# A change to a kernel

A Trainium2 kernel in Tile for eight cores. Each change is traced through the code before it is run; then its result is given, and at the end why.

## The inputs

From the reference program:

~~~python
D_MODEL = 1024
BATCH = 1
SEQ = 1024
DEPTH = 2
CHUNK = 64
NORM_EPS = 1e-6
A_HEAD_DIM = 64
A_WIDTH = D_MODEL // 2
A_HEADS = A_WIDTH // A_HEAD_DIM
A_DECAY_LORA = 64
A_ICLR_LORA = 64
A_VRES_LORA = 32
A_GATE_LORA = 128
A_GN_EPS = 64e-5
B_HEAD_DIM = 128
B_WIDTH = D_MODEL // 2
B_HEADS = B_WIDTH // B_HEAD_DIM
B_CONV = 4
EVEN_IN = 3 * A_WIDTH + 4 * B_WIDTH + 2 * B_HEADS
MIX_WIDTH = A_WIDTH + B_WIDTH
C_HEAD_DIM = 64
C_HEADS = D_MODEL // C_HEAD_DIM
C_WIDTH = C_HEADS * C_HEAD_DIM
C_WINDOW_CHUNKS = 8
C_MAX_REL = 256
D_FF = 4 * D_MODEL
PLE_DIM = 256
N_EVEN = (DEPTH + 1) // 2
N_ODD = DEPTH // 2
kernel_name = 'hybrid_rwkv7_gdn_chunkattn_trunk'
~~~

The reference program's inputs, by name, type and shape, before any split over the cores:

~~~text
x: bfloat16 [1, 1024, 1024]
p: bfloat16 [2, 1, 1024, 256]
norm_mix_g: bfloat16 [2, 1024]
norm_ffn_g: bfloat16 [2, 1024]
even_w_in: bfloat16 [1, 1024, 3592]
rwkv_mu_proj: bfloat16 [1, 3, 512]
rwkv_mu_lora: bfloat16 [1, 3, 1024]
rwkv_w0: bfloat16 [1, 512]
rwkv_w1: bfloat16 [1, 1024, 64]
rwkv_w2: bfloat16 [1, 64, 512]
rwkv_a0: bfloat16 [1, 512]
rwkv_a1: bfloat16 [1, 1024, 64]
rwkv_a2: bfloat16 [1, 64, 512]
rwkv_g1: bfloat16 [1, 1024, 128]
rwkv_g2: bfloat16 [1, 128, 512]
rwkv_k_k: bfloat16 [1, 512]
rwkv_k_a: bfloat16 [1, 512]
rwkv_r_k: bfloat16 [1, 8, 64]
rwkv_ln_g: bfloat16 [1, 512]
rwkv_ln_b: bfloat16 [1, 512]
rwkv_v_mu: bfloat16 [0, 1024]
rwkv_v0: bfloat16 [0, 512]
rwkv_v1: bfloat16 [0, 1024, 32]
rwkv_v2: bfloat16 [0, 32, 512]
gdn_conv_w: bfloat16 [1, 4, 1536]
gdn_a_log: bfloat16 [1, 4]
gdn_dt_bias: bfloat16 [1, 4]
gdn_norm_g: bfloat16 [1, 128]
even_w_out: bfloat16 [1, 1024, 1024]
attn_w_qkv: bfloat16 [1, 1024, 3072]
attn_q_g: bfloat16 [1, 64]
attn_k_g: bfloat16 [1, 64]
attn_rel_bias: bfloat16 [1, 16, 513]
attn_w_out: bfloat16 [1, 1024, 1024]
mlp_w1: bfloat16 [2, 1024, 4096]
mlp_w2: bfloat16 [2, 4096, 1024]
ple_w_proj: bfloat16 [2, 256, 1024]
ple_norm_g: bfloat16 [2, 1024]
ple_w_gate: bfloat16 [2, 1024, 1024]
~~~

## The kernel

This version passes the check below. Parts that the changes do not touch are left out, as marked.

~~~python
import math
import numpy as np
import concourse.bass as bass
from concourse import mybir
AF = mybir.ActivationFunctionType
ALU = mybir.AluOpType
AX = mybir.AxisListType
BF = mybir.dt.bfloat16
FH = mybir.dt.float16
F32 = mybir.dt.float32
FR = mybir.dt.float32r
ALL = [list(range(8))]
# ... lines 13 to 48 left out
class Emit:
# ... lines 50 to 88 left out
    def rms_rows(self, pool, x, gB, out, nm):
        nc = self.nc
        junk = pool.tile([128, 1024], BF, name="junk", tag="junk")
        ssq = pool.tile([128, 1], F32, name="ssq" + nm)
        nc.scalar.activation(junk[:], x, AF.Square, accum_out=ssq[:])
        rs = pool.tile([128, 1], F32, name="rs" + nm)
        nc.vector.tensor_scalar(rs[:], ssq[:], 1.0 / 1024, 1e-6, op0=ALU.mult, op1=ALU.add)
        nc.gpsimd.tensor_tensor(rs[:], rs[:], self.mhalf[:, 0:1], op=ALU.pow)
# ... lines 97 to 105 left out
    def setup(self):
# ... lines 107 to 127 left out
        self.phalf = cp.tile([128, 8], F32, name="phalf")
        nc.vector.memset(self.phalf[:], 0.5)
# ... lines 130 to 142 left out
    def load_a(self, pa):
# ... lines 144 to 152 left out
        x = ins["x"][0].rearrange("(c two p) d -> c p two d", p=128, two=2)
# ... lines 154 to 196 left out
        for i, nm in enumerate(("rwkv_w0", "rwkv_a0")):
            ld(out=wa0[:, :, i * 64:i * 64 + 64], in_=ins[nm][0:1, :].unsqueeze(1).to_broadcast([1, 4, 64]))
# ... lines 199 to 228 left out
    def front(self, pa, K, C, R):
# ... lines 230 to 243 left out
        ssq = pa.tile([128, 8], F32, name="ssq")
# ... lines 245 to 248 left out
        def square(c):
            junk = pa.tile([128, 1024], BF, name="junk", tag="junk", bufs=1)
            A.activation(junk[:], xt(c), AF.Square, accum_out=ssq[:, c:c + 1])
        def rsq(c):
            V.tensor_scalar(rs[:, c:c + 1], ssq[:, c:c + 1], 1.0 / 1024, 1e-6, op0=ALU.mult, op1=ALU.add)
            G.tensor_tensor(rs[:, c:c + 1], rs[:, c:c + 1], self.mhalf[:, 0:1], op=ALU.pow)
# ... lines 255 to 290 left out
        g0b = g0[:].unsqueeze(1).to_broadcast([128, 3, 8])
# ... lines 292 to 294 left out
        for i, (a, b) in enumerate(((0, 64), (64, 128), (128, 256))):
            for dst, sc, eng in ((la, gmv, G), (lb, gmu, V)):
                eng.tensor_tensor(dst[:, :, a:b], lw[:, :, a:b], sc[:, i, :].unsqueeze(2).to_broadcast([128, 8, b - a]), op=ALU.mult)
# ... lines 298 to 307 left out
        V.tensor_scalar(mf[:, 2:4], self.mup[:], -1.0, 1.0, op0=ALU.mult, op1=ALU.add)
# ... lines 309 to 335 left out
        V.tensor_scalar(hm[:, 128:256], tg[:], 0.5, 0.5, op0=ALU.mult, op1=ALU.add)
        hid = self.hid = B.tile([128, 8, 256], FH, name="hid")
        with tc.collective(replica_groups=ALL, shared_outs=[hid[:]], sems=1) as cc:
            (recv,) = cc.sems
            inc = cc.remote_dma_broadcast_einops(hid[:], hm[:], remote_sem=recv, repeat="R p f -> S p R f")
            cc.wait_inc(recv, inc, acquire=[hid[:]])
# ... lines 342 to 353 left out
        def conv(i, hf):
# ... lines 355 to 363 left out
            V.scalar_tensor_tensor(st[:, hf * 512:hf * 512 + 512], th[0:n, :], 1.0, ps[0:n, :], op0=ALU.add, op1=ALU.mult)
# ... lines 365 to 377 left out
        bc = lambda t: t[:].unsqueeze(1).to_broadcast([128, 8, 64])
        tt = lambda o, a, b, op: V.tensor_tensor(o, a, b, op=op)
        t1 = R.tile([128, 8, 64], FH, name="t1")
        tt(t1[:], k, bc(self.kkB), ALU.mult)
        sq = R.tile([128, 8, 64], F32, name="sq", tag="f2", bufs=2)
# ... lines 383 to 385 left out
        rn = R.tile([128, 8], F32, name="rn")
        V.tensor_reduce(rn[:], sq[:], axis=AX.X, op=ALU.add)
        V.tensor_scalar(rn[:], rn[:], 1e-6, None, op0=ALU.add)
        G.tensor_tensor(rn[:], rn[:], self.mhalf[:, 0:8], op=ALU.pow)
# ... lines 390 to 392 left out
        kah = R.tile([128, 64], F32, name="kah")
        V.tensor_scalar(kah[:], self.kaB[:], 0.5, None, op0=ALU.mult)
        kam = R.tile([128, 64], F32, name="kam")
        V.tensor_scalar(kam[:], self.kaB[:], -0.5, 1.0, op0=ALU.mult, op1=ALU.add)
# ... lines 397 to 401 left out
        kk = R.tile([128, 8, 64], FH, name="kk")
        tt(kk[:], t1[:], rn[:].unsqueeze(2).to_broadcast([128, 8, 64]), ALU.mult)
# ... lines 404 to 420 left out
        sgw = R.tile([128, 8, 128], F32, name="sgw")
        for h in range(2):
            A.activation(sgw[:, h * 4:h * 4 + 4, :].rearrange("p c j -> p (c j)"), psw[h][:], AF.Tanh, scale=0.5)
        sg = R.tile([128, 8, 64], FR, name="sg")
        V.tensor_scalar(sg[:], sgw[:, :, 0:64], 0.5, 0.5, op0=ALU.mult, op1=ALU.add)
# ... lines 426 to 434 left out
        aa = R.tile([128, 8, 64], FH, name="aa")
        V.tensor_scalar(aa[:], tha, 0.5, 0.5, op0=ALU.mult, op1=ALU.add)
        bb = self.bb = R.tile([128, 8, 64], FH, name="bb")
        tt(bb[:], kk[:], aa[:], ALU.mult)
        eG, eGn, eX, eS = [R.tile([128, 8, 64], F32, name=f"e{n}") for n in "GNXS"]
# ... lines 440 to 452 left out
        V.tensor_scalar(y[:], ba[:, :, 1], al32[:, 1:2], None, op0=ALU.add)
# ... lines 454 to 464 left out
        At = R.tile([128, 8, 64], FR, name="At")
        V.scalar_tensor_tensor(At[:], kk[:], -1.0, eX[:], op0=ALU.mult, op1=ALU.mult)
        Bt = R.tile([128, 8, 64], FR, name="Bt")
        tt(Bt[:], bb[:], eGn[:], ALU.mult)
        t2 = R.tile([128, 8, 64], F32, name="t2", tag="f2", bufs=2)
        tt(t2[:], tha, bc(kah), ALU.mult)
        tt(t2[:], t2[:], bc(kam), ALU.add)
        k2 = self.k2 = R.tile([128, 8, 64], FH, name="k2")
        tt(k2[:], t2[:], k, ALU.mult)
        Kt = R.tile([128, 8, 64], FR, name="Kt")
        tt(Kt[:], k2[:], eGn[:], ALU.mult)
        Rt = R.tile([128, 8, 64], FR, name="Rt")
# ... lines 477 to 483 left out
        def inner_t(c):
# ... lines 485 to 487 left out
            BTs[c] = R.tile([64, 512], FR, name="BT", tag="BT", bufs=4)
# ... lines 489 to 511 left out
        V.tensor_scalar(be[:], be[:], 0.5, 0.5, op0=ALU.mult, op1=ALU.add)
# ... lines 513 to 516 left out
        V.scalar_tensor_tensor(g[:], y[:], 0.0, ny[:], op0=ALU.max, op1=ALU.add)
# ... lines 518 to 564 left out
        V.tensor_tensor(self.Ds[:], Dm[:], self.lt16.unsqueeze(1).to_broadcast([128, 8, 128]), op=ALU.mult)
# ... lines 566 to 574 left out
        G.tensor_tensor(self.diagD[:], self.id16[0:64, 0:64].unsqueeze(1).to_broadcast([64, 16, 64]), D[:].unsqueeze(2).to_broadcast([64, 16, 64]), op=ALU.mult)
# ... lines 576 to 581 left out
    def invert(self, C, AT, nm, act):
# ... lines 583 to 586 left out
        nc.vector.tensor_tensor(TT, AT, self.m1.unsqueeze(1).to_broadcast([128, 8, 128]), op=ALU.mult)
        nc.vector.tensor_tensor(TT, TT, self.id16.unsqueeze(1).to_broadcast([128, 8, 128]), op=ALU.add)
# ... lines 589 to 593 left out
        for i, b in enumerate((2, 4, 8, 16, 32)):
            nb = 128 // (2 * b)
            Z = zs[i]
            v4 = lambda t, h: t.rearrange("p c (n two b) -> p c n two b", two=2, b=b)[:, :, :, h, :]
# ... lines 598 to 602 left out
            nc.vector.tensor_tensor(v4(Z, 0), pv(ps), self.zm[i].rearrange("p (n b) -> p n b", b=b).unsqueeze(1).to_broadcast([128, 8, nb, b]), op=ALU.mult)
# ... lines 604 to 620 left out
            else:
                nc.vector.tensor_tensor(v4(TT, 1), v4(TT, 1), pv(pa), op=ALU.add)
            yield None
        yield TT
    def rwkv_mid(self, C, TT):
# ... lines 626 to 635 left out
        for h in range(2):
# ... lines 637 to 640 left out
            nc.vector.tensor_tensor(MT[:, h * 8:h * 8 + 8, :], self.diagD[:, h * 8:h * 8 + 8, :], ps[0:64, :].rearrange("p (c j) -> p c j", c=8), op=ALU.add)
# ... lines 642 to 645 left out
            nc.vector.tensor_tensor(QT[:, h * 4:h * 4 + 4, :], self.R16[:, h * 4:h * 4 + 4, :], ps[0:64, :].rearrange("p (c j) -> p c j", c=4), op=ALU.add)
# ... lines 647 to 668 left out
            self.py = self.psc.tile([128, 64], F32, name="py", tag="py", bufs=2)
# ... lines 670 to 675 left out
    def post_prep(self, C):
        nc = self.nc
        B = self.B
        bc = lambda t: t[:].unsqueeze(1).to_broadcast([128, 8, 64])
# ... lines 680 to 683 left out
        nc.vector.tensor_reduce(bs[:], bon[:], axis=AX.X, op=ALU.add)
# ... lines 685 to 688 left out
        nc.gpsimd.tensor_tensor(bv[:], self.V, bs[:].unsqueeze(2).to_broadcast([128, 8, 64]), op=ALU.mult)
        self.SG = sg = B.tile([128, 8, 64], F32, name="sgate")
        nc.vector.scalar_tensor_tensor(sg[:], self.tgate[:], 1.0, self.gate, op0=ALU.add, op1=ALU.mult)
# ... lines 692 to 694 left out
        nc.gpsimd.tensor_tensor(bv[:], bv[:], bc(self.lnbB), op=ALU.add)
# ... lines 696 to 700 left out
    def rwkv_out(self, C, h, dst):
# ... lines 702 to 709 left out
        nc.vector.tensor_scalar(vr[:], vr[:], 0.0, 64e-5, op0=ALU.max, op1=ALU.add)
        nc.gpsimd.tensor_tensor(vr[:], vr[:], self.mhalf[:, 0:4], op=ALU.pow)
# ... lines 712 to 721 left out
        nc.vector.tensor_tensor(dst[:, cs, :], self.Y[:, cs, :], self.BV[:, cs, :], op=ALU.add)
# ... lines 723 to 735 left out
    def gdn_rows(self, K, C):
# ... lines 737 to 739 left out
        b3 = lambda a, n: a.unsqueeze(2).to_broadcast([128, 8, n])
# ... lines 741 to 768 left out
        nc.vector.tensor_tensor(Dm[:], Dm[:], self.le16.unsqueeze(1).to_broadcast([128, 8, 128]), op=ALU.mult)
# ... lines 770 to 777 left out
        for e in range(2):
            nc.gpsimd.tensor_tensor(dG[:].rearrange("p (c e) t -> p c e t", e=2)[:, :, e, :], self.id16.unsqueeze(1).to_broadcast([128, 8, 128]), b3(E[:, 16 + e * 8:24 + e * 8], 128), op=ALU.mult)
            yield
    def gdn_mid(self, C, TT):
        nc = self.nc
        self.UW = UW = C.tile([128, 8, 192], FH, name="UW")
        for h in range(4):
# ... lines 785 to 793 left out
            else:
                nc.vector.tensor_tensor(UW[:, h * 2:h * 2 + 2, :], ps[:, 0:384].rearrange("p (c j) -> p c j", c=2), self.be[:, h * 2:h * 2 + 2].unsqueeze(2).to_broadcast([128, 2, 192]), op=ALU.mult)
        self.MTg = MT = C.tile([128, 16, 128], FH, name="MTg")
        self.QTg = QT = C.tile([128, 8, 128], FH, name="QTg")
        self.S = C.tile([128, 17, 64], FH, name="S")
        nc.gpsimd.memset(self.S[:, 0, :], 0.0)
# ... lines 800 to 820 left out
    def gdn_step(self, ch):
# ... lines 822 to 824 left out
        S, UW = self.S, self.UW
        if ch < 15:
# ... lines 827 to 829 left out
            nc.tensor.matmul(ps, self.MTg[:, ch, :], S[:, ch, :], start=False, stop=True)
            nc.vector.tensor_copy(S[:, ch + 1, :], ps)
# ... lines 832 to 834 left out
        nc.tensor.matmul(self.po[r, :], self.QTg[:, c, r], S[:, ch, :], start=False, stop=(e == 1), skip_group_check=True)
        if e == 1:
            nc.vector.tensor_tensor(self.dst_g[:, c, :], self.po[:], self.SG[:, c, :], op=ALU.mult)
            nc.scalar.activation(self.junk[:], self.po[:], AF.Square, accum_out=self.ossq[:, c:c + 1])
# ... lines 839 to 844 left out
    def mix_ffn(self, P, F, xr, yT, y_mid, wo, gB, w1, w2, wg, pn, spare, out):
# ... lines 846 to 849 left out
        ssq = P.tile([128, 2], F32, name="fss", tag="fss")
# ... lines 851 to 859 left out
        for n in range(2):
            nc.vector.tensor_tensor(xr[:, sl[n]], xr[:, sl[n]], po[n][:], op=ALU.add)
# ... lines 862 to 868 left out
        for n in range(2):
            junk = P.tile([128, 512], BF, name="junk", tag="junk", bufs=2)
            nc.scalar.activation(junk[:], xr[:, sl[n]], AF.Square, accum_out=ssq[:, n:n + 1])
        nc.vector.tensor_tensor(rs[:, 0:1], ssq[:, 0:1], ssq[:, 1:2], op=ALU.add)
        nc.vector.tensor_scalar(rs[:, 0:1], rs[:, 0:1], 1.0 / 1024, 1e-6, op0=ALU.mult, op1=ALU.add)
# ... lines 874 to 896 left out
        for n in range(2):
            nc.vector.scalar_tensor_tensor(xr[:, sl[n]], po[n][:], rs[:, 0:1], xr[:, sl[n]], op0=ALU.mult, op1=ALU.add)
            nc.scalar.activation(xh[:, sl[n]], xr[:, sl[n]], AF.Copy)
            nc.vector.tensor_tensor(xr[:, sl[n]], xr[:, sl[n]], pn[:, sl[n]], op=ALU.add)
# ... lines 901 to 909 left out
    def ple_load(self, i):
        nc, ins = self.nc, self.ins
        P = self.pp
# ... lines 913 to 919 left out
    def ple_pre(self, lds):
        nc = self.nc
        P = self.pp
# ... lines 923 to 937 left out
        ssq = P.tile([128, 4], F32, name="pssq")
        rs = P.tile([128, 2], F32, name="prs")
        for i in range(2):
            pn = self.pn[i]
            for n in range(2):
# ... lines 943 to 949 left out
                nc.scalar.activation(pht[:], pn[:, sl], AF.Square, accum_out=ssq[:, i * 2 + n:i * 2 + n + 1])
        s2 = ssq[:].rearrange("p (i n) -> p i n", n=2)
        nc.gpsimd.tensor_tensor(rs[:], s2[:, :, 0], s2[:, :, 1], op=ALU.add)
        nc.gpsimd.tensor_scalar(rs[:], rs[:], 4.0 / 1024, 4e-6, op0=ALU.mult, op1=ALU.add)
        nc.gpsimd.tensor_tensor(rs[:], rs[:], self.mhalf[:, 0:2], op=ALU.pow)
# ... lines 955 to 965 left out
        nc, ins, pid, cp, P = self.nc, self.ins, self.pid, self.lp, self.pp
# ... lines 967 to 977 left out
    def attn_weights(self):
        nc, cp, P = self.nc, self.lp, self.pp
        self.wa16 = self.wa[:].bitcast(FH)
        for k in range(8):
            nc.vector.tensor_scalar(self.wa16[:, k, :], self.wa[:, k, :], self.g1[:, k:k + 1], None, op0=ALU.mult)
        self.qkg = cp.tile([128, 2], F32, name="qkg")
        nc.vector.tensor_copy(self.qkg[:], self.qgb[:])
    def attention(self, P, hall, dst):
        nc = self.nc
        with self.tc.manual_schedule(engines={ET.PE, ET.Activation, ET.DVE}):
            kT = P.tile([128, 1024], FH, name="akT")
            qTs = [P.tile([128, 1024], FH, name=f"aqT{h}") for h in range(2)]
            for h in range(2):
                nc.gpsimd.memset(qTs[h][64 - h * 64:128 - h * 64, :], 0.0)
            V = P.tile([128, 8, 128], FH, name="aV")
            pq = {(i, hf): self.pst() for hf in range(2) for i in (1, 0)}
            pv = self.psa.tile([128, 1024], F32, name="sc", tag="sc")
            rr = [P.tile([128, 1024], F32, name=f"arr{i}") for i in range(2)]
            sqs = {}
            def passes(i, hf, kh):
                for k in range(kh * 4, kh * 4 + 4):
                    nc.tensor.matmul(pq[i, hf][:], self.wa16[:, k, i * 128:(i + 1) * 128], hall[kh][:, hf * 4:hf * 4 + 4, k % 4, :], start=(k == 0), stop=(k == 7), skip_group_check=True)
                if kh:
                    sqs[i, hf] = P.tile([128, 512], BF, name="asq", tag="asq", bufs=4)
                    nc.scalar.activation(sqs[i, hf][:], pq[i, hf][:], AF.Square)
            def vpass(kh, bs=range(8)):
                for b in bs:
                    for k in range(kh * 4, kh * 4 + 4):
                        nc.tensor.matmul(pv[:, b * 128:(b + 1) * 128], hall[kh][:, b, k % 4, :], self.wa16[:, k, 256:384], start=(k == 0 and b % 4 == 0), stop=(k == 7), skip_group_check=True)
            def sums(i):
                p2 = self.psa.tile([128, 1024], F32, name="sc", tag="sc")
                for hf in range(2):
                    nc.tensor.matmul(p2[:, hf * 512:hf * 512 + 512], self.blkbf[:], sqs[i, hf][:], start=True, stop=True)
                nc.scalar.activation(rr[i][:], p2[:], AF.Ln, scale=1.0 / 64, bias=self.bias[:, 0:1])
            for i in (1, 0):
                for hf in range(2):
                    passes(i, hf, 0)
            vpass(0)
            vpass(1)
            for h in range(2):
                nc.vector.tensor_copy(V[:, h * 4:h * 4 + 4, :].rearrange("p a t -> p (a t)"), pv[:, h * 512:h * 512 + 512])
            passes(1, 0, 1)
            passes(1, 1, 1)
            passes(0, 0, 1)
            sums(1)
            passes(0, 1, 1)
            sums(0)
            def finish(hf):
                sl = slice(hf * 512, hf * 512 + 512)
                for i in (1, 0):
                    if i == 0:
                        nc.scalar.activation(rr[i][:, sl], rr[i][:, sl], AF.Exp, scale=-0.5, bias=self.bias[:, 3:4])
                    else:
                        nc.scalar.activation(rr[i][:, sl], rr[i][:, sl], AF.Exp, scale=-0.5)
                    for r, o in ((slice(0, 128), kT),) if i else ((slice(0, 64), qTs[0]), (slice(64, 128), qTs[1])):
                        nc.vector.scalar_tensor_tensor(o[r, sl], pq[i, hf][r, :], self.qkg[r, i:i + 1], rr[i][r, sl], op0=ALU.mult, op1=ALU.mult)
            finish(0)
        for b in range(8):
            k0 = max(0, b - 4)
            nk = (b - k0 + 1) * 128
            off = 640 - nk
            for h in range(2):
                r = slice(h * 64, h * 64 + 64)
                ps = self.psa.tile([128, 1024], F32, name="sc", tag="sc")
                for a in range(0, nk, 512):
                    n = min(512, nk - a)
                    nc.tensor.matmul(ps[:, a:a + n], self.idbf[:], self.bm[h][:, off + a:off + a + n], start=True, stop=False)
                    nc.tensor.matmul(ps[:, a:a + n], qTs[h][:, b * 128:(b + 1) * 128], kT[:, k0 * 128 + a:k0 * 128 + a + n], start=False, stop=True)
                mx = P.tile([128, 1], F32, name="mx", tag="mx", bufs=4)
                nc.vector.tensor_reduce(mx[:], ps[:, 0:nk], axis=AX.X, op=ALU.max, negate=True)
                pr = P.tile([128, 640], FH, name="pr", tag="pr", bufs=3)
                sm = P.tile([128, 1], F32, name="sm", tag="sm", bufs=4)
                nc.scalar.activation(pr[:, 0:nk], ps[:, 0:nk], AF.Exp, bias=mx[:, 0:1], accum_out=sm[:])
                nc.vector.reciprocal(sm[:], sm[:])
                pt = self.pst((128, 1024), FH)
                for j in range(nk // 128):
                    nc.tensor.transpose(pt[:, j * 128:(j + 1) * 128], pr[:, j * 128:(j + 1) * 128], self.id16)
                pts = P.tile([128, 640], FH, name="pts", tag="pts", bufs=3)
                nc.vector.tensor_copy(pts[:, 0:nk], pt[:, 0:nk])
                po = self.pst()
# ... lines 1058 to 1064 stand in the diff
        from contextlib import ExitStack
        self.psx, self.flip = None, 0
        with ExitStack() as st:
            self.cp = cp = st.enter_context(tc.sbuf_pool(name="cp", bufs=1))
            self.psp = st.enter_context(tc.psum_pool(name="psp", bufs=4))
            if DEBUG:
                self.dbgp = st.enter_context(tc.sbuf_pool(name="dbgp", bufs=1))
            self.idbf = cp.tile([128, 128], BF, name="idbf")
            self.blkbf = cp.tile([128, 128], BF, name="blkbf")
            self.setup()
            with ExitStack() as sL, ExitStack() as sx:
                self.psx = sx.enter_context(tc.psum_pool(name="psx", bufs=4))
                self.B = B = sL.enter_context(tc.sbuf_pool(name="B", bufs=1))
                K = sL.enter_context(tc.sbuf_pool(name="K", bufs=1))
                self.C1 = C1 = sL.enter_context(tc.sbuf_pool(name="C1", bufs=1))
                with tc.sbuf_pool(name="R", bufs=1) as R, tc.sbuf_pool(name="pa", bufs=1, side="right") as pa, tc.manual_schedule():
                    self.front(pa, K, C1, R)
                self.lp = lp = st.enter_context(tc.sbuf_pool(name="lp", bufs=1, side="right", reuse_waits="tile"))
                a2a = lp.tile([128, 8, 132], FH, name="a2a")
                a2r = lp.tile([128, 8, 132], FH, name="a2r")
                xr = lp.tile([128, 1024], F32, name="xr")
                wA = st.enter_context(tc.sbuf_pool(name="wst", bufs=3, side="right", reuse_waits="tile"))
                sx.close()
                self.psx = None
                self.psc = sL.enter_context(tc.psum_pool(name="psc", bufs=1, reuse_waits="tile"))
                C = sL.enter_context(tc.sbuf_pool(name="C", bufs=1, reuse_waits="tile"))
                sI = ExitStack()
                wI = sI.enter_context(tc.sbuf_pool(name="wI", bufs=1, side="right", reuse_waits="tile"))
                I = wI.tile([128, 8, 1024], BF, name="I", tag="wst")[:].bitcast(FH)
                sP = ExitStack()
                self.pp = sP.enter_context(tc.sbuf_pool(name="pp", bufs=1, side="right", reuse_waits="tile"))
                xb = self.pp.tile([128, 1024], BF, name="xb")
                nc.sync.dma_start(out=xb[:], in_=ins["x"][0, bass.ds(self.pid * 128, 128), :])
                ld = [self.ple_load(i) for i in range(2)]
                self.attn_load()
                gf = [self.bcast_row(lp, ins["norm_ffn_g"][i:i + 1, :], 1024, f"gf{i}", nc.sync) for i in range(2)]
# ... lines 1101 to 1112 stand in the diff
                            yield
                        yield from self.rwkv_mid(C, t)
                        yield from self.rwkv_steps(C, a2a[:, :, 0:64])
                    def gd():
                        yield
                        yield from self.gdn_pre(K, C1)
                        for t in self.invert(I, self.ATg, "g", False):
                            yield
                        yield from self.gdn_mid(C, t)
                        yield from self.gdn_steps()
                    def ple():
                        for _ in range(9):
                            yield
                        yield from self.ple_pre(ld)
                        nc.scalar.activation(xr[:], xb[:], AF.Copy)
                        nc.scalar.activation(self.idbf[:], self.id16, AF.Copy)
                        nc.scalar.activation(self.blkbf[:], self.blk16, AF.Copy)
                    def other():
                        for _ in range(3):
                            yield
# ... lines 1133 to 1145 stand in the diff
                w1_0.append(self.piece(("w1", 0, 3), wB, g))
                w2_0 = [self.piece(("w2", 0, q), wB, g) for q in range(3)]
                self.fill(self.pst(), 12)
                yT = P.tile([128, 8, 128], FH, name="yT", tag="yT")
                def y_T(h):
                    ps = self.pst((128, 512), FH)
                    for r in range(8):
                        k, e = divmod(r, 2)
                        nc.tensor.transpose(ps[e * 64:e * 64 + 64, k * 128:(k + 1) * 128], a2r[:, r, h * 64:h * 64 + 64], self.id16)
# ... lines 1155 to 1164 stand in the diff
                w2_0.append(self.piece(("w2", 0, 3), wA, g))
                wg0 = self.piece(("wg", 0, 0), wA, g)
                sq = P.tile([128, 2], F32, name="ssql1")
                def out0(n, sl, th):
                    nc.vector.tensor_tensor(xr[:, sl], xr[:, sl], th[:], op=ALU.add)
                    junk = P.tile([128, 512], BF, name="junk", tag="junk", bufs=2)
                    nc.scalar.activation(junk[:], xr[:, sl], AF.Square, accum_out=sq[:, n:n + 1])
                with tc.sbuf_pool(name="F0", bufs=1) as F:
                  with tc.manual_schedule(engines={ET.PE, ET.Activation, ET.DVE}):
                    self.mix_ffn(P, F, xr, yT, lambda: y_T(1), wo0, gf[0], w1_0, w2_0, wg0, self.pn[0], self.attn_weights, out0)
                sP.close()
                sI.close()
                with tc.sbuf_pool(name="At", bufs=1, reuse_waits="tile") as A:
                    hn = P.tile([128, 1024], FH, name="hn", tag="hn")
                    rs = P.tile([128, 1], F32, name="rsl1")
                    nc.vector.tensor_tensor(rs[:], sq[:, 0:1], sq[:, 1:2], op=ALU.add)
                    nc.vector.tensor_scalar(rs[:], rs[:], 1.0 / 1024, 1e-6, op0=ALU.mult, op1=ALU.add)
                    nc.gpsimd.tensor_tensor(rs[:], rs[:], self.mhalf[:, 0:1], op=ALU.pow)
                    hmine = P.tile([128, 8, 128], FH, name="hTf", tag="hTf")
                    hall = [A.tile([128, 8, 4, 128], FH, name=f"hall{i}") for i in range(2)]
                    with tc.collective(replica_groups=ALL, shared_outs=[t[:] for t in hall], sems=2) as cc:
                        inc = []
                        for n in range(2):
                            sl = slice(n * 512, (n + 1) * 512)
                            nc.vector.tensor_scalar(hn[:, sl], xr[:, sl], rs[:, 0:1], None, op0=ALU.mult)
                            self.rows_T(P, hn[:, sl], n, hmine, self.id16, FH, "a")
                            inc.append(cc.remote_dma_broadcast_einops(hall[n][:].rearrange("p r k t -> p r (k t)"), hmine[:, n * 4:n * 4 + 4, :].rearrange("p k t -> p (k t)"), remote_sem=cc.sems[n], repeat="R p f -> S p R f"))
                        for n in range(2):
                            cc.wait_inc(cc.sems[n], inc[n], acquire=[hall[n][:]])
                    self.fill(self.pst(), 10)
                    g = hall[1][0:1, 0, 0, 0:1]
                    wo1 = self.piece(("wo1", 0, 0), wB, g)
                    w1_1 = [self.piece(("w1", 1, q), wB, g) for q in range(3)]
                    w1_1.append(self.piece(("w1", 1, 3), wA, g))
                    oat = P.tile([128, 8, 128], FH, name="yT", tag="yT")
                    self.attention(A, hall, oat)
                    orc = P.tile([128, 8, 128], FH, name="hn", tag="hn")
                    with tc.collective(replica_groups=ALL, shared_outs=[orc[:]], sems=1) as cc:
                        (recv,) = cc.sems
                        inc = cc.remote_dma_broadcast_einops(orc[:], oat[:], remote_sem=recv, rearrange="R p S f -> S p R f")
                        cc.wait_inc(recv, inc, acquire=[orc[:]])
                    w2_1 = [self.piece(("w2", 1, q), wA, orc[0:1, 0, 0:1]) for q in range(2)]
                    yT2 = P.tile([128, 8, 128], FH, name="yT", tag="yT")
                    self.transpose8(orc[:].rearrange("p r f -> p (r f)"), yT2[:])
                w2_1 += [self.piece(("w2", 1, q), wB) for q in (2, 3)]
                wg1 = self.piece(("wg", 1, 0), wB)
                with tc.sbuf_pool(name="F1", bufs=1, reuse_waits="tile") as F:
                    od = self.outs[0][0].rearrange("(r p) d -> p r d", p=128)
                    xo = [P.tile([128, 512], BF, name=f"xo{n}") for n in range(2)]
                    xall = [F.tile([128, 8, 512], BF, name=f"xall{n}") for n in range(2)]
                    def out1(n, sl, th):
                        nc.vector.tensor_tensor(xo[n][:], xr[:, sl], th[:], op=ALU.add)
                    with tc.manual_schedule(engines={ET.PE, ET.Activation, ET.DVE}):
                      self.mix_ffn(P, F, xr, yT2, lambda: None, wo1, gf[1], w1_1, w2_1, wg1, self.pn[1], lambda: None, out1)
                    with tc.collective(replica_groups=ALL, shared_outs=[t[:] for t in xall], sems=2) as cc:
                        inc = [cc.remote_dma_broadcast_einops(xall[n][:], xo[n][:], remote_sem=cc.sems[n], repeat="R p f -> S p R f") for n in range(2)]
                        for n in range(2):
                            cc.wait_inc(cc.sems[n], inc[n], acquire=[xall[n][:]])
                    for n in range(2):
                        nc.sync.dma_start(out=od[:, :, n * 512:(n + 1) * 512], in_=xall[n][:])
    def tr_blocks(self, a2r, yT):
        nc = self.nc
        ps = self.pst((128, 1024), FH)
        for k in range(8):
            nc.tensor.transpose(ps[:, k * 128:(k + 1) * 128], a2r[:, k, 0:128], self.id16)
        d = yT[:].rearrange("p k t -> p (k t)")
        nc.vector.tensor_copy(d[:, 0:512], ps[:, 0:512])
        nc.scalar.activation(d[:, 512:1024], ps[:, 512:1024], AF.Copy)
    def rwkv_steps(self, C, dst):
        out = iter(())
        for ch in range(16):
            self.rwkv_step(ch)
            yield
            next(out, None)
            if ch % 8 == 7:
                out = self.rwkv_out(C, ch // 8, dst)
                next(out)
        yield from out
    def gdn_steps(self):
        for ch in range(16):
# ... lines 1245 to 1264 left out
~~~

## The check

Each version is built for the chip and then run in the instruction-level simulator with its race detector on. The run must end, and the outputs must be finite and agree with the reference within bounds. A version can fail by a data race, a semaphore race, a deadlock, NaN or inf, wrong values, a read of memory that it has not written, or a refusal by the build. The simulator fills memory that was never written with NaN and refuses most reads of bytes that still belong to an earlier tile. Tile gives a tile its slot at its first write; tiles of one tag take their slots in the order in which the code first writes them, while other ready work may be reordered; a deadlock over slots is found when the kernel is built.

## Change 1, to the kernel above

~~~diff
--- before.py
+++ after.py
@@ -1058,7 +1058,7 @@
                 for j in range(nk // 128):
                     nc.tensor.matmul(po[:, 0:64], pts[:, j * 128:(j + 1) * 128], V[:, k0 + j, r], start=(j == 0), stop=(j == nk // 128 - 1))
                 nc.scalar.activation(dst[:, b, r], po[:, 0:64], AF.Copy, scale=sm[:, 0:1])
-                if b == 0 and h == 0:
+                if b == 1 and h == 0:
                     finish(1)
     def run(self):
         tc, nc, ins = self.tc, self.nc, self.ins
@@ -1101,12 +1101,12 @@
                 wo0 = self.piece(("wo0", 0, 0), wA)
                 w1_0 = [self.piece(("w1", 0, q), wA) for q in range(2)]
                 with tc.manual_schedule(engines=ENGS):
-                    nc.gpsimd.memset(a2a[:, :, 129:132], 0.0)
+                    nc.gpsimd.memset(a2a[:, :, 130:132], 0.0)
                     for h in range(2):
                         nc.gpsimd.memset(self.bm[h][0:64, 576:640], -1e30)
                         nc.gpsimd.memset(self.bm[h][64:128, 0:64], -1e30)
                     res = {}
-                    ssq = self.ossq = C.tile([128, 8], F32, name="ossq")
+                    self.ossq = a2a[:].bitcast(F32)[:, :, 64]
                     self.dst_g = a2a[:, :, 64:128]
                     def rw():
                         for t in self.invert(I, self.ATr, "r", True):
@@ -1133,13 +1133,12 @@
                         yield from self.gdn_rows(K, C1)
                         yield from self.post_prep(C1)
                     self.drain([rw(), gd(), other(), ple()])
-                    nc.vector.tensor_scalar(ssq[:], ssq[:], 1.0 / 128, None, op0=ALU.mult)
-                    nc.gpsimd.tensor_tensor(a2a[:, :, 128:129], ssq[:].unsqueeze(2), self.phalf[:].unsqueeze(2), op=ALU.pow)
                 w1_0.append(self.piece(("w1", 0, 2), wI))
                 tc.no_sync_barrier()
             with tc.collective(replica_groups=ALL, shared_outs=[a2r[:]], sems=1) as cc:
                 (recv,) = cc.sems
-                inc = cc.remote_dma_broadcast_einops(a2r[:], a2a[:], remote_sem=recv, rearrange="R p S f -> S p R f")
+                u16 = mybir.dt.uint16
+                inc = cc.remote_dma_broadcast_einops(a2r[:].bitcast(u16), a2a[:].bitcast(u16), remote_sem=recv, rearrange="R p S f -> S p R f")
                 cc.wait_inc(recv, inc, acquire=[a2r[:]])
             with tc.sbuf_pool(name="wst2", bufs=4, reuse_waits="tile") as wB, tc.sbuf_pool(name="P", bufs=1, reuse_waits="tile") as P, tc.psum_pool(name="psa", bufs=2, reuse_waits="tile") as self.psa:
                 g = a2r[0:1, 0, 0:1]
@@ -1155,10 +1154,9 @@
                     nc.scalar.activation(yT[:, h * 4:h * 4 + 4, :].rearrange("p k t -> p (k t)"), ps[:], AF.Copy)
                 y_T(0)
                 s4 = P.tile([128, 4], F32, name="s4")
-                s8 = P.tile([128, 8], F32, name="s8")
-                nc.vector.tensor_tensor(s8[:].unsqueeze(2), a2r[:, :, 128:129], a2r[:, :, 128:129], op=ALU.mult)
-                ss = s8[:].rearrange("p (h two) -> p h two", two=2)
-                nc.vector.scalar_tensor_tensor(s4[:], ss[:, :, 0], 1e-6, ss[:, :, 1], op0=ALU.add, op1=ALU.add)
+                ss = a2r[:].bitcast(F32)[:, :, 64].rearrange("p (h two) -> p h two", two=2)
+                nc.vector.tensor_tensor(s4[:], ss[:, :, 0], ss[:, :, 1], op=ALU.add)
+                nc.vector.tensor_scalar(s4[:], s4[:], 1.0 / 128, 1e-6, op0=ALU.mult, op1=ALU.add)
                 nc.gpsimd.tensor_tensor(s4[:], s4[:], self.mhalf[:, 0:4], op=ALU.pow)
                 yv = a2r[:, :, 64:128].rearrange("p (h two) d -> p h two d", two=2)
                 nc.vector.tensor_tensor(yv, yv, s4[:].unsqueeze(2).unsqueeze(3).to_broadcast([128, 4, 2, 64]), op=ALU.mult)
~~~

### Trace

1. The hunks in order.
 - `attention`: the call `finish(1)` moves from after (b=0, h=0) to after (b=1, h=0). It touches `pq[1,1]` and `pq[0,1]` in PSUM, `rr`, and columns 512:1024 of `kT` and `qTs`.
 - `run`, pad and statistic: the memset shrinks from `129:132` to `130:132`, and `self.ossq` becomes `a2a[:].bitcast(F32)[:, :, 64]` instead of an fp32 [128, 8] tile in `C`.
 - The final scale and the square root into `a2a[:, :, 128:129]` are removed.
 - The exchange from `a2a` to `a2r` is issued on uint16 views.
 - The consumer: `s8` goes, and `s4` comes from fp32 column 64 of `a2r`.

2. Layout of `a2a`, tile `[128, 8, 132]` FH. A row of the middle dimension is 132 × 2 = 264 bytes, or 66 fp32 words exactly. Word 64 is bytes 256 to 259, the fp16 columns 128 and 129. For c=0 the byte offset is 256, for c=3 it is 792 + 256 = 1048, for c=7 it is 1848 + 256 = 2104. All are multiples of 4. The Trainium skill's SBUF page asks that an operand start at a multiple of its element size, and pool padding keeps the tile base aligned. The view is legal.

3. Does every byte sent have a writer? Columns 0:64 come from `self.rwkv_steps(C, a2a[:, :, 0:64])`, and 64:128 from `self.dst_g[:, c, :]` in `gdn_step`. Columns 128 and 129 come from `accum_out=self.ossq[:, c:c + 1]`, and 130 and 131 from the new memset. The loop `for ch in range(16)` reaches `if e == 1:` at odd steps: ch=1 gives c=0, ch=7 gives c=3, ch=15 gives c=7. All eight words are written. 128 + 2 + 2 = 132, with no hole and no overlap.

4. Is the new accumulator destination legal, and does it need a seed? `self.ossq` was a tile sliced as `[:, c:c+1]`. The AP is [128, 8] with step 66, and the slice is [128, 1] fp32 in SBUF. ScalarE writes SBUF. The old `ossq` had no memset in the printed code and its first read was the removed scaling, so the output replaces rather than adds to its target. The partition still comes from dim 0. Lines 839 to 844 are left out; the printed use of `ossq` takes a plain slice, which works on an AP.

5. Ordering inside `a2a`. DVE writes `dst_g`, ScalarE writes word 64, GpSimd writes the pad. The byte ranges are disjoint, so even a conservative dependency would only add a wait that follows program order, and such waits cannot form a cycle. The removed GpSimd `pow` was the last writer of column 128. Now the last writer is the c=7 ScalarE accumulation. The send `a2a[:].bitcast(u16)` reads the whole tile, and Tile derives its wait from accesses to that tile, ScalarE's included. `tc.no_sync_barrier()` was there before and is not what supplies that wait; the tile history is.

6. Does the uint16 view alter the exchange? FH to uint16 keeps the shape [128, 8, 132] and the element size, so `"R p S f -> S p R f"` sees the same dimensions, R=8 and f=132. Source and destination have the same dtype, so no cast occurs; the DMA page of the Trainium skill ties casts to a dtype difference. Raw halves of an fp32 number, which as fp16 could look like NaN, travel as integers. The semaphore `recv`, `inc` and `acquire=[a2r[:]]` are unchanged, and the acquire covers all bytes of `a2r`, including those later read as fp32.

7. Consumer arithmetic. `ss` is `a2r` word 64 over eight sources, [128, 8], split into (4, 2) with steps 132 and 66 words. `s4 = ss0 + ss1`, then ×1/128 plus 1e-6, then `pow` with `mhalf[:, 0:4]`. Before, each core sent sqrt(ssq/128) in fp16, the receiver squared it, and added both halves plus 1e-6. The two formulas agree: mean square over 128 columns plus epsilon. The new one loses less precision. Shapes are all [128, 4], SBUF only, fp32, so VectorE and GpSimd accept them. Pairing source r=2h with 2h+1 matches `yv`'s `(h two)` split. The source's word for block c goes to core c, as `a2a[:, c, 64:128]` does, so statistic and data travel together.

8. Leftover names: printed `run` code uses local `ssq` and `s8` only in removed lines. `phalf` is still written in `setup` and merely loses a reader.

9. Moved `finish(1)`: who needs its columns? Block b reads `qTs` columns b·128 and keys `k0*128` up to (b+1)·128. placeholder The first read of column 512 is at b=4, long after the new call following (1, 0) in program order. The read-after-write dependency is kept.

10. PSUM slots: `psp` has four slots and `self.psx` is None, so `pst` is left with `psp`; its body is left out. The four `pq` tiles fill all four. `finish(0)` frees `pq[1,0]` and `pq[0,0]`. The trip (0, 0) takes two for `pt` and `po`. Previously `finish(1)` then stood next. Now (0, 1) and (1, 0) ask for four more tiles while `pq[1,1]` and `pq[0,1]` wait in program order. Does a cycle form?

11. With slots from the free pool, `pt` of (0, 0) is freed by `tensor_copy(pts...)` and `po` by the Copy activation into `dst`; (0, 1) then takes those two, and (1, 0) takes them again. Two slots are enough for one trip, since a trip holds only `pt` and `po`. With strict rotation instead, `pt` of (0, 1) could wait for a `pq` slot. The readers in `finish(1)` need only `pq`, `rr` and `qkg`, none made by that trip. The `for b` loop lies outside the `manual_schedule` block, so those ready instructions may be issued ahead. Either way no cycle closes.

12. The other slots of the loop: `sc` has two buffers, and each is freed by the trip's max and Exp. `finish(1)` uses none. `sm`, `mx`, `pr` and `pts` are not touched by the move. The in-place Exp of `rr[i][:, sl]` is ordered after `sums`, as both are ScalarE work on the same tile with tracked dependencies.

13. Weighing. No fault was found. The riskiest access is the fp32 accumulator word inside the fp16 exchange tile; it closes with `[:, :, 64]` on 66-word rows together with the memset of `130:132`, and the uint16 send keeps its bits. The second risk is the PSUM slots under the later `finish(1)`, closed by the two slots that `finish(0)` frees. What remains is unseen handling of a size-changing bitcast. The forecast is a pass.

Verdict before the run: it passes the check (chance of passing: 86 in 100).

### Result

The version passed the check.

## Why change 1 passed

A near version produced NaN or inf:

~~~text
concourse.bass_interp.WorkerFailure: Worker process crashed during simulation: 1 (exit code 1), 2 (exit code 1), 3 (exit code 1), 4 (exit code 1), 5 (exit code 1), 7 (exit code 1), 8 (exit code 1)
Worker 1 raised bass_rust.NonfiniteError: a2a_1012 has 7 nan elements, 0.04142992424242424%
(The other workers' errors are in this exception's `raised`, and on stderr.)
~~~

From that version to this one:

~~~diff
--- before.py
+++ after.py
@@ -1059,5 +1059,5 @@
                     nc.tensor.matmul(po[:, 0:64], pts[:, j * 128:(j + 1) * 128], V[:, k0 + j, r], start=(j == 0), stop=(j == nk // 128 - 1))
                 nc.scalar.activation(dst[:, b, r], po[:, 0:64], AF.Copy, scale=sm[:, 0:1])
-                if b == 0 and h == 0:
+                if b == 1 and h == 0:
                     finish(1)
     def run(self):
@@ -1138,5 +1138,6 @@
             with tc.collective(replica_groups=ALL, shared_outs=[a2r[:]], sems=1) as cc:
                 (recv,) = cc.sems
-                inc = cc.remote_dma_broadcast_einops(a2r[:], a2a[:], remote_sem=recv, rearrange="R p S f -> S p R f")
+                u16 = mybir.dt.uint16
+                inc = cc.remote_dma_broadcast_einops(a2r[:].bitcast(u16), a2a[:].bitcast(u16), remote_sem=recv, rearrange="R p S f -> S p R f")
                 cc.wait_inc(recv, inc, acquire=[a2r[:]])
             with tc.sbuf_pool(name="wst2", bufs=4, reuse_waits="tile") as wB, tc.sbuf_pool(name="P", bufs=1, reuse_waits="tile") as P, tc.psum_pool(name="psa", bufs=2, reuse_waits="tile") as self.psa:
~~~

The riskiest place is the word that now carries the statistic. `self.ossq = a2a[:].bitcast(F32)[:, :, 64]` puts an fp32 sum of squares over fp16 columns 128 and 129 of each 132-column row. The low half of an fp32 number is arbitrary bits, and read as fp16 it is NaN whenever its five exponent bits are all ones and its mantissa is not zero.

The line that keeps this right is the send: `a2a[:].bitcast(u16)` into `a2r[:].bitcast(u16)`. As integers the halves have no NaN. The consumer reads them only as `a2r[:].bitcast(F32)[:, :, 64]`, a finite sum.

The near version sent `a2a[:]` as FH. Its message, `a2a_1012 has 7 nan elements, 0.04142992424242424%`, fits a [128, 132] fp16 piece: 16896 elements, and 7/16896 is that percentage. Columns of never-written memory would hold NaN throughout, 128 at a time, not 7. Random low halves would give about 1 in 32, or 4 of the 128 in such a piece, and seven is in that range. The message does not name the columns, but the pass narrows them: columns 0 to 127 are read as fp16 after the exchange, so a NaN there would have stopped the run, and columns 130 and 131 are zeros. The other line that differs moves `finish(1)`, which comes after this exchange and does not touch `a2a`. That a nonfinite element stops the run comes from the message; that it is judged in the dtype of the view through which the bytes are read is settled from the simulator's source, and the pass under the uint16 views agrees with it. The copy itself would move the same bytes on a chip (not run).

The trace in hindsight. The forecast was right. Step 6 decided it: halves that "as fp16 could look like NaN, travel as integers". Steps 2, 3 and 7 recount correctly: 264-byte rows, word 64 at byte 256, eight accumulations, four pairs.

Step 10 rested on the left-out body of `pst`, step 3 partly on left-out lines of `gdn_step`, and step 11 on a guess between free-pool and rotating slots. The result settles that the build accepts the moved `finish(1)` with these slots and the fp32 accumulator view; it says nothing about speed.

To carry over. When fp32 words are packed into an fp16 tile that is then sent, check under which dtype each transfer and reader names those bytes, because the simulator's finiteness check can fail the fp16 reading of a sound fp32 value.
